# A change to a kernel

A Trainium2 kernel in raw Bass. Each change is traced through the code before it is run; then its result is given, and at the end why.

## The inputs

From the reference program:

~~~python
D_MODEL = 1024
BATCH = 1
SEQ = 512
DEPTH = 1
GRID_W = 64
CTX_LEN = 256
DN_HEADS = 4
DN_DK = 128
DN_DV = 128
DN_QK = DN_HEADS * DN_DK
DN_WIDTH = DN_HEADS * DN_DV
DN_CONV_DIM = 2 * DN_QK + DN_WIDTH
SHORT_CONV = 7
CHUNK = 64
CF_CH = 512
CF_K = 31
D_MIX = DN_WIDTH + CF_CH
OFF_Z = DN_CONV_DIM
OFF_BA = OFF_Z + DN_WIDTH
OFF_CF = OFF_BA + 4 * DN_HEADS
D_IN = OFF_CF + 2 * CF_CH
N_EXPERTS = 64
TOP_K = 6
N_GROUPS = 8
TOPK_GROUPS = 4
D_EXPERT = 256
D_SHARED = 256
ROUTED_SCALE = 2.5
MOE_BLOCK = 128
EPS = 1e-6
DEPTH_2 = 2
HEAD_DIM = 64
D_MIX_2 = D_MODEL
N_GH = 4
GROUP_W = N_GH * HEAD_DIM
IDX_HEADS = 8
IDX_DIM = 64
TOPK_MAX = 256
RET_THETA = 10000.0
GLA_DK = HEAD_DIM // 2
GLA_RANK = 16
GLA_TAU = 16.0
DIFF_DK = HEAD_DIM // 2
ROPE_THETA = 500000.0
ROPE_FRAC = 4
D_FF = 4 * D_MODEL
Q_BLOCK = 128
NEG_INF = -1e30
IN_COLS = sum(IN_SPLITS)
_drawn_inputs = setup_inputs
def setup_inputs(seed=0):
    out = dict(first_inputs(seed))
    for name, value in second_inputs(seed + 1).items():
        if name != "x":
            out[name + "_2"] = value
    return out
def setup_inputs(seed=0):
    import zlib
    import numpy as np
    out = dict(_drawn_inputs(seed))
    spreads = {}
    factors = {'c_ctx': 3.892,
     'dn_norm_g': 2.672,
     'cf_ln_g': 2.974,
     'cf_ln_b': 3.465,
     'attn_pre_g_2': 2.794,
     'attn_post_g_2': 5.723,
     'mlp_pre_g_2': 5.631,
     'mlp_post_g_2': 5.83,
     'gla_ba_2': 5.307,
     'lam_q1_2': 5.341,
     'lam_k1_2': 4.022,
     'lam_q2_2': 8.0,
     'lam_k2_2': 6.051,
     'head_norm_g_2': 5.362}
    for name, (base, spread) in spreads.items():
        noise = np.random.default_rng([zlib.crc32(name.encode()), seed]).standard_normal(out[name].shape)
        drawn = base * np.exp(spread * noise) if base else spread * noise
        out[name] = jnp.asarray(drawn.astype(out[name].dtype))
    for name, factor in factors.items():
        out[name] = (out[name] * factor).astype(out[name].dtype)
    return out
~~~

## The kernel

This version passes the check below. Parts that the changes do not touch are left out, as marked.

~~~python
from contextlib import ExitStack
import math
import numpy as np
import concourse.bass as bass
from concourse import mybir
F32 = mybir.dt.float32
I32 = mybir.dt.int32
U32 = mybir.dt.uint32
ACT = mybir.ActivationFunctionType
ALU = mybir.AluOpType
AX = mybir.AxisListType
P = 128
T = 512
NT = T // P
D = 1024
KD = D // P
# ... lines 17 to 30 left out
        self.sem = nc.alloc_semaphore(name)
        ctx.sems.append(self.sem)
        self.n = self.base = 0
    def up(self, by=1):
        self.n += by
        return by
# ... lines 37 to 42 left out
        self.nc, self.banks, self.ident = nc, banks, ident
        self.turned, self.copied = Signal(ctx, nc, name + "_turned"), Signal(ctx, nc, name + "_copied")
    def pe(self, blocks):
        n = self.turned.n
        if n >= len(self.banks):
            self.nc.tensor.wait_ge(self.copied.sem, n - len(self.banks) + 1)
        for src, bank_cols in blocks:
            mm = self.nc.tensor.transpose(self.banks[n % len(self.banks)][0:src.shape[1], bank_cols], src,
                                          self.ident[0:src.shape[0], 0:src.shape[0]])
        mm.then_inc(self.turned.sem, self.turned.up())
# ... lines 53 to 60 left out
        self.bank, self.ones, self.out = bank, ones, out
        self.halves = [(w.rearrange("(k p) n -> p k n", p=P)[:, :, c:c + self.HALF], cond)
                       for w, cond in jobs for c in range(0, w.shape[1], self.HALF)]
        self.tiles = len(self.halves) // 2
        self.loaded = [Signal(ctx, nc, f"{name}_loaded{r}") for r in range(len(slots))]
        self.step, self.scaled, self.reduced, self.copied = (
            Signal(ctx, nc, f"{name}_{s}") for s in ("step", "scaled", "reduced", "copied"))
        self.stored = [Signal(ctx, nc, f"{name}_stored{r}") for r in range(2)]
        self.given, self.product, self.copy = 0, 0, 0
# ... lines 70 to 108 left out
    def pe(self):
        n = self.product
        self.product += 1
        pe = self.nc.tensor
        pe.wait_ge(self.scaled.sem, 2 * (n + 1))
        if n >= 1:
            pe.wait_ge(self.copied.sem, n)
        pe.matmul(self.bank, self.ones, self.acc[n % 2], start=True, stop=True).then_inc(self.reduced.sem, self.reduced.up())
# ... lines 117 to 130 left out
class RowModulation:
# ... lines 132 to 136 left out
        self.tiles = len(self.parts)
        self.loaded = [Signal(ctx, nc, f"{name}_loaded{r}") for r in range(len(slots))]
        self.product, self.copied = Signal(ctx, nc, f"{name}_product"), Signal(ctx, nc, f"{name}_copied")
# ... lines 140 to 145 left out
    def pe(self, bank, half):
        n, pe, depth, width = self.product.n, self.nc.tensor, len(self.slots), self.COLS // self.GROUPS
        w, cond = self.slots[n % depth], self.parts[n][1]
        if half == 0:
            pe.wait_ge(self.loaded[n % depth].sem, 16 * (n // depth + 1))
            if n >= 1:
                pe.wait_ge(self.copied.sem, n)
        for k in range(half * KD // 2, (half + 1) * KD // 2):
            for g in range(self.GROUPS):
                mm = pe.matmul(bank[32 * g:32 * g + 1, 0:width], cond[:, k:k + 1], w[:, k, g * width:(g + 1) * width],
                               start=k == 0, stop=k == KD - 1)
        if half == 1:
            mm.then_inc(self.product.sem, self.product.up())
    def act(self, bank):
        n, act, width = self.copied.n, self.nc.scalar, self.COLS // self.GROUPS
        used = 32 * (self.GROUPS - 1) + 1
        act.wait_ge(self.product.sem, n + 1)
        if n >= 2:
            act.wait_ge(self.stored[n % 2].sem, 16 * (n // 2))
        act.activation(self.rows[n % 2][0:used, :], bank[0:used, 0:width], ACT.Copy).then_inc(self.copied.sem, self.copied.up())
# ... lines 166 to 168 left out
    def wait_stored(self, eng):
        for r in range(2):
            eng.wait_ge(self.stored[r].sem, 16 * (self.tiles // 2))
NC_ = 256
NCT = NC_ // P
TA = NC_ + T
NTA = TA // P
H1 = 4
TAPS = 7
PAD = TAPS // 2
A_COLS = (0, 512, 1024, 1536, 2048, 2064, 2576, 3088)
# ... lines 180 to 183 left out
V_MOD, V_GMIX, V_C, V_CC, V_CFB, V_CONV = 0, 16, 24, 32, 40, 44
# ... lines 185 to 187 left out
AK_ID, AK_TRI, AK_BLK, AK_HALF, AK_ONE, AK_EYE = (n * P for n in (0, 1, 3, 4, 6, 7))
# ... lines 189 to 212 left out
def mixers(nc, X, x_in, c, ctx_in, c_ctx, w_mod, b_mod, g_mix, w_in, w_out, conv_w, a_log, dt_bias, norm_g,
           cf_w, cf_b, cf_ln_g, cf_ln_b, c_2, mod_w_2, mod_later, consts):
    pe_, act_, dve_, pool_ = nc.tensor, nc.scalar, nc.vector, nc.gpsimd
    with Scope(nc) as ctx:
        def sb(name, cols, parts=P, dt=F32):
            return ctx.enter_context(nc.sbuf_tensor(f"{name}_a", [parts, cols], dt))
        def sig(name):
            return Signal(ctx, nc, f"{name}_a")
        CBW = TA + 4 * PAD
        COW = CBW - 2 * PAD
        AR = sb("arena", KD * TA + H1 * TA + 2 * CBW + 2 * COW)
        ring = sb("ring", 2 * 4096)
        K = sb("consts", AK_COLS)
        QK = sb("kT_qT", H1 * TA + H1 * T)
        TOK = sb("tok", 2 * NTA * 512)
        Z = sb("z", NT * 512)
        CFO = sb("cf_o", 8 * T + NT * 512)
        SQ = sb("squares", 2 * TA)
# ... lines 231 to 233 left out
        VR, VC = SQ, sb("vcols", 2 * P)
        MC = sb("modcols", 32)
        S = sb("small", 512)
        NG, LG, LB = sb("norm_g", P), sb("ln_g", 512), sb("ln_b", 512)
        PS = ctx.enter_context(nc.psum_tensor("ps_a", [P, 8, 512], F32))
        def part(tile, first, n, **k):
            v = tile[:, first:first + n]
            return v.rearrange("p (a b) -> p a b", **k) if k else v
        x3 = part(X, 0, NT * D, a=NT)
        c3 = part(Z, 0, NCT * D, a=NCT)
        xn = part(TOK, 0, NTA * D, a=NTA)
        hT = part(AR, 0, KD * TA, a=KD)
        vT = part(AR, KD * TA, H1 * TA, a=H1)
        o_ = (KD + H1) * TA
        cb = [part(AR, o_ + n * CBW, CBW) for n in range(2)]
        co = [part(AR, o_ + 2 * CBW + n * COW, COW) for n in range(2)]
        kT, qT = part(QK, 0, H1 * TA, a=H1), part(QK, H1 * TA, H1 * T, a=H1)
        ktok, vtok = part(TOK, 0, NTA * 512, a=NTA), part(TOK, NTA * 512, NTA * 512, a=NTA)
# ... lines 252 to 254 left out
        ident, ones = part(K, AK_ID, P), part(K, AK_ONE, P)
# ... lines 256 to 258 left out
        vc, vb = part(VC, 0, P), part(VC, P, P)
        mc = part(MC, 0, 32, b=2)
        ms, rs = S[:, 0:8], S[:, 8:16]
        COND = sb("cond", 48)
        cse_all, cse, cse2, csc, csc2 = COND[:, 0:24], COND[:, 0:16], COND[:, 16:24], COND[:, 24:40], COND[:, 40:48]
        csc_k = csc.rearrange("p (s k) -> p k s", s=2)
        own_v, own_a, own_g = sig("dve"), sig("act"), sig("pool")
        minus_half = S[:, 472:488]
        def heads4(a):
            return a.rearrange("p (h w) -> p h w", h=4)
        def rep(m, n=4):
            return m.rearrange("p (o w) -> p o w", o=1).to_broadcast([P, n, m.shape[1]])
        def cols(w, a, b):
# ... lines 272 to 281 stand in the diff
        taken, owed = [0], [False]
        def product(out, lhsT, rhs, start, stop):
            mm = pe_.matmul(out, lhsT, rhs, start=start, stop=stop)
            if owed[0]:
                owed[0] = False
                mm.then_inc(w_used.sem, w_used.up())
            return mm
        def slot(n):
            k, w = tiles[n].shape[1], tiles[n].shape[2]
# ... lines 291 to 296 stand in the diff
            n = taken[0]
            taken[0] += 1
            owed[0] = n > w_used.n
            pe_.wait_ge(w_loaded[slot_of[n]].sem, 16 * loads_of(n))
            return slot(n)
        ld_ident, ld_const, ld_x, ld_ctx, ld_vec, ld_gate, ld_bc = (sig(n) for n in ("ld_ident", "ld_const", "ld_x", "ld_ctx", "ld_vec", "ld_gate", "ld_bc"))
# ... lines 303 to 305 left out
        dtb, alog = S[:, 48:56], S[:, 56:64]
        def loads_sp(sp):
            sp.dma_start(K[:, AK_ID:AK_TRI], consts[:, AK_ID:AK_TRI]).then_inc(ld_ident.sem, ld_ident.up(16))
            sp.dma_start(x3, x_in.rearrange("(t p) d -> p t d", p=P)).then_inc(ld_x.sem, ld_x.up(16))
            sp.dma_start(c3, ctx_in.rearrange("(t p) d -> p t d", p=P)).then_inc(ld_ctx.sem, ld_ctx.up(16))
        def loads_act(act):
# ... lines 312 to 314 left out
            for r, src in ((V_MOD, b_mod[0:D]), (V_MOD + 8, b_mod[D:2 * D]), (V_GMIX, g_mix), (V_C, c), (V_CC, c_ctx), (V_CFB, cf_b)):
# ... lines 316 to 326 left out
        vec_turned, vec_cols, silu_e, silu = sig("vec_turned"), sig("vec_cols"), sig("silu_e"), sig("silu")
        ps_zero = sig("ps_zero")
        def cond_pe():
            pe_.wait_ge(ld_ident.sem, 16)
            pe_.wait_ge(ld_vec.sem, 16 * N_VEC)
            pe_.transpose(PS[:, 0, 0:P], VR[:, 0:P], ident)
            pe_.transpose(PS[:, 0, P:P + CB2 + 8], VR[0:CB2 + 8, P:2 * P], ident[0:CB2 + 8, 0:CB2 + 8]).then_inc(vec_turned.sem, vec_turned.up())
        def cond_act():
            act_.wait_ge(vec_cols.sem, 1)
# ... lines 336 to 342 stand in the diff
            dve_.tensor_scalar(cse_all, cse_all, 1.0, None, ALU.add).then_inc(own_v.sem, own_v.up())
            dve_.wait_ge(own_v.sem, own_v.n)
            dve_.reciprocal(cse_all, cse_all).then_inc(own_v.sem, own_v.up())
            dve_.wait_ge(own_v.sem, own_v.n)
            dve_.tensor_tensor(csc, cse, vc[:, V_C:V_C + 16], ALU.mult).then_inc(silu.sem, silu.up())
# ... lines 348 to 415 stand in the diff
        BEFORE_STATE = 0
        def later_halves(s):
            if s == 0:
# ... lines 419 to 423 left out
        p_mm, p_ev, cb_zero, conv, conv_silu = sig("p_mm"), sig("p_ev"), sig("cb_zero"), sig("conv"), sig("conv_silu")
        X0 = NC_ + 2 * PAD
        def spans(n):
# ... lines 427 to 444 stand in the diff
        def proj_act():
            def silu_of(n):
                act_.wait_ge(conv.sem, n + 1)
                b = co[n % 2]
                if n < 8:
                    act_.activation(dst(n)[:, 0:NC_], b[:, 0:NC_], ACT.Silu)
                    act_.activation(dst(n)[:, NC_:TA], b[:, X0:X0 + T], ACT.Silu).then_inc(conv_silu.sem, conv_silu.up())
# ... lines 452 to 471 stand in the diff
                    dve_.wait_ge(conv_silu.sem, n - 1)
                a = spans(n)
                b, o = cb[n % 2], co[n % 2][:, a:COW]
                chunk = (4 + n) % 12 if n < 8 else n - 8
                for j in range(TAPS):
                    tap = vc[:, V_CONV + 12 * j + chunk:V_CONV + 12 * j + chunk + 1]
                    src = b[:, a + j:COW + j]
                    if j == 0:
                        ins = dve_.tensor_scalar(o, src, tap, None, ALU.mult)
                    else:
                        ins = dve_.scalar_tensor_tensor(o, src, tap, o, ALU.mult, ALU.add)
                    signal = conv if j == TAPS - 1 else own_v
                    ins.then_inc(signal.sem, signal.up())
                    dve_.wait_ge(signal.sem, signal.n)
        z_mm, z_ev, ba_mm, ba_ev, cg_mm, ca_mm, cf_ev = (sig(n) for n in ("z_mm", "z_ev", "ba_mm", "ba_ev", "cg_mm", "ca_mm", "cf_ev"))
        ba_row, ba_rows, BAR = sig("ba_row"), sig("ba_rows"), SQ[:, 0:NC_]
        def glu_pe(signal, free):
            w = take()
            for cch in range(4):
                if free is not None:
                    pe_.wait_ge(free.sem, cch + 1)
                for k in range(KD):
                    mm = product(PS[:, 4 + cch, :], w[:, k, cch * P:(cch + 1) * P], hT[:, k, NC_:TA], start=k == 0, stop=k == KD - 1)
                mm.then_inc(signal.sem, signal.up())
        def ba_pe():
            w = take()
            pe_.wait_ge(l_ev.sem, 12)
            for k in range(KD):
                for j in range(NTA // 2):
                    mm = product(PS[32 * j:32 * j + 16, 0, 0:NC_], w[:, k, :], hT[:, k, j * NC_:(j + 1) * NC_], start=k == 0, stop=k == KD - 1)
            mm.then_inc(ba_mm.sem, ba_mm.up())
        def ba_turn_pe():
            pe_.wait_ge(ba_row.sem, 1)
            for half in range(2):
                mm = pe_.transpose(PS[:, 1, half * P:half * P + 80], BAR[0:80, half * P:(half + 1) * P], ident[0:80, 0:80])
            mm.then_inc(ba_rows.sem, ba_rows.up())
        def z_pe():
            w = take()
            for t in range(NT):
# ... lines 511 to 514 left out
                for k in range(KD):
                    mm = product(PS[:, 2 + t % 2, :], hT[:, k, NC_ + t * P:NC_ + (t + 1) * P], w[:, k, :], start=k == 0, stop=k == KD - 1)
                mm.then_inc(z_mm.sem, z_mm.up())
        def glu_act():
            for cch in range(4):
                act_.wait_ge(cg_mm.sem, 1 + cch)
                act_.activation(cy[:, cch, :], PS[:, 4 + cch, :], ACT.Sigmoid).then_inc(cf_ev.sem, cf_ev.up())
        def ba_act():
            act_.wait_ge(ba_mm.sem, 1)
            act_.activation(BAR[0:80, :], PS[0:80, 0, 0:NC_], ACT.Copy).then_inc(ba_row.sem, ba_row.up())
        def ba_rows_act():
            act_.wait_ge(ba_rows.sem, 1)
            ba_s = S[:, 64:160].rearrange("p (s d c) -> p s d c", s=NTA, d=2)
            for half in range(2):
                src = PS[:, 1, half * P:half * P + 96].rearrange("p (j c) -> p j c", c=32)[:, :, 0:8]
                act_.activation(ba_s[:, half::2, 0, :], src, ACT.Copy).then_inc(ba_ev.sem, ba_ev.up())
            for step in range(NTA):
                t = TILE_AT[1][step]
                at = t % 2 * P + t // 2 * 32 + 8
                act_.activation(ba_s[:, step, 1, :], PS[:, 1, at:at + 8], ACT.Copy).then_inc(ba_ev.sem, ba_ev.up())
# ... lines 535 to 539 left out
        def cf_product_dve(cch):
            dve_.wait_ge(cf_ev.sem, cch + 1)
            dve_.wait_ge(ca_mm.sem, cch + 1)
            y = cy[:, cch, :]
            dve_.tensor_tensor(y, y, PS[:, 4 + cch, :], ALU.mult).then_inc(cf_read.sem, cf_read.up())
            dve_.wait_ge(cf_read.sem, cf_read.n)
        def cf_conv_dve(cch):
            y, o = cy[:, cch, :], cc[:, cch, :]
            mid = GROWS - 1
            dve_.tensor_scalar(o, y, vb[:, mid * 4 + cch:mid * 4 + cch + 1], vc[:, V_CFB + cch:V_CFB + cch + 1], ALU.mult, ALU.add).then_inc(own_v.sem, own_v.up())
# ... lines 550 to 565 left out
        def squares_act():
            for m in range(8):
                act_.wait_ge(conv_silu.sem, m + 1 if m < 4 else m + 5)
                act_.activation(sqb[m], vec_of(m)[0], ACT.Square).then_inc(l_sq.sem, l_sq.up())
        def l2_act():
            for n in range(2):
                for m in range(4 * n, 4 * n + 4):
                    act_.wait_ge(l_mm.sem, m + 1)
                    _, pieces, bank = vec_of(m)
                    for j, (a, b) in enumerate(pieces):
                        act_.activation(sqb[m][:, a:b], PS[:, bank + j, 0:b - a], ACT.Ln, bias=EPS).then_inc(l_ev.sem, l_ev.up())
                act_.wait_ge(l_ev.sem, l_ev.n)
                act_.activation(sq_all[n], sq_all[n], ACT.Exp, scale=-0.5,
                                bias=0.0 if n == 0 else -0.5 * float(np.log(P))).then_inc(l_rs.sem, l_rs.up())
# ... lines 580 to 1049 left out
        def cf_copy_act():
            for t in range(NT):
                b = cfturn.bank(act_)
                act_.activation(cft[:, t, :], b, ACT.Copy, accum_out=mu[:, t:t + 1]).then_inc(cfturn.copied.sem, cfturn.copied.up())
        def cf_square_act():
            act_.wait_ge(cf_sum.sem, 1)
            for t in range(NT):
                act_.activation(cc[:, t, :], cft[:, t, :], ACT.Square, bias=mu[:, t:t + 1], accum_out=vr[:, t:t + 1]).then_inc(cf_sq.sem, cf_sq.up())
        def cf_root_act():
            act_.wait_ge(cf_sq.sem, NT)
            act_.activation(vr, vr, ACT.Ln, scale=1.0 / 512, bias=EPS).then_inc(own_a.sem, own_a.up())
            act_.wait_ge(own_a.sem, own_a.n)
            act_.activation(vr, vr, ACT.Exp, scale=-0.5).then_inc(cf_rs.sem, cf_rs.up())
# ... lines 1063 to 1099 left out
        def heads_dve():
# ... lines 1101 to 1110 left out
            for t in range(NT):
                for half in range(2):
                    c_ = slice(half * 512, (half + 1) * 512)
# ... lines 1114 to 1116 left out
                    dve_.tensor_tensor(tmp, PS[:, n % 4, :], GB[:, c_], ALU.mult).then_inc(own_v.sem, own_v.up())
                    dve_.wait_ge(own_v.sem, own_v.n)
                    dve_.tensor_tensor(x3[:, t, c_], x3[:, t, c_], tmp, ALU.add).then_inc(w_fin.sem, w_fin.up())
        def heads_out_act(k):
            turn = cturn_h if k >= 4 else dturn_h
            b = turn.bank(act_)
            act_.activation(heT[:, k, :], b, ACT.Copy).then_inc(turn.copied.sem, turn.copied.up())
        def heads_turn_pe(k):
            turn, src = (cturn_h, cft) if k >= 4 else (dturn_h, o3)
            turn.pe([(src[:, t, (k % 4) * P:(k % 4 + 1) * P], slice(t * P, (t + 1) * P)) for t in range(NT)])
# ... lines 1127 to 1139 left out
        def heads_pe():
            w = [take(), None]
            pe_.wait_ge(w_loaded[slot_of[taken[0]]].sem, 16 * loads_of(taken[0]))
            w[1] = slot(taken[0])
            def out_pe(n, k):
                t, half, c = n // 2, n % 2, (k + 4) % KD
                return product(PS[:, n % 4, :], heT[:, c, t * P:(t + 1) * P], w[c // 4][:, c % 4, half * 512:(half + 1) * 512],
# ... lines 1147 to 1159 left out
                    mm = out_pe(n, k)
                mm.then_inc(w_mm.sem, w_mm.up())
        block = ctx.enter_context(nc.Block())
        @block.sync
# ... lines 1164 to 1170 stand in the diff
                    later.load(sp, 0)
                    sp.wait_ge(z_mm.sem, NT)
                    for m in range(1, later.tiles):
# ... lines 1174 to 1180 stand in the diff
            for dst, src in ((GB, mod_later[0:D]), (GBB, b_mod[2 * D:3 * D])):
                sp.dma_start(dst[:, :], src.rearrange("(a n) -> a n", a=1).to_broadcast([P, D])).then_inc(ld_gate.sem, ld_gate.up(16))
        @block.gpsimd
        def _(pool):
            root_pool()
            heads_pool()
# ... lines 1187 to 1194 stand in the diff
            glu_pe(ca_mm, cf_ev)
            ba_pe()
            turn_kv_pe()
            ba_turn_pe()
            z_pe()
            delta_pe()
            heads_pe()
# ... lines 1202 to 1211 stand in the diff
            l2_act()
            ba_act()
            turned_kv_act()
            ba_rows_act()
# ... lines 1216 to 1219 left out
            z_act((2, 3))
            delta_act()
            heads_act()
            later.wait_stored(act)
# ... lines 1224 to 1232 stand in the diff
                cf_product_dve(cch)
                cf_conv_dve(cch)
            cf_product_dve(2)
            cf_product_dve(3)
# ... lines 1237 to 1247 left out
N_BIG, LOOPED, UNROLL, N_EARLY = 16, 2, 2, 3
EMPTY = 65536
N_PAIR = (NE - N_BIG) // 2
N_OVER = 32
N_HUGE = 2
N_STATIC = N_PAIR + N_BIG + N_HUGE - LOOPED
FIRST_OVER = N_PAIR + N_BIG + N_HUGE
# ... lines 1255 to 1258 left out
BK_ID, BK_STRICT, BK_ONES, BK_TOK, BK_IOTA = 0, P, 2 * P, 3 * P, 3 * P + NT
# ... lines 1260 to 1264 left out
def moe_constants():
# ... lines 1266 to 1276 left out
    first = np.maximum(N_EARLY - np.arange(NE), 0) * 1024.0
    c[0, BK_EARLY:BK_EARLY + NE] = first
    c[0:NE, BK_FIRST] = first
# ... lines 1280 to 1282 left out
def moe(nc, X, mod, b_mod, g_ffn, router_w, router_bias, w_gate, w_up, w_down, s_gate, s_up, s_down,
        g_final, consts, XN, tile_src, tile_dst, tile_loaded, first_vectors, vectors_loaded, unit, first_rs):
    pe_, act_, dve_, pool_ = nc.tensor, nc.scalar, nc.vector, nc.gpsimd
    h_rows = nc.dram_tensor("h_rows", [T, D], F32).ap()
    y_rows = nc.dram_tensor("y_rows", [T * 8, D], F32).ap()
    with Scope(nc) as ctx:
        def sb(name, cols, parts=P, dt=F32):
            return ctx.enter_context(nc.sbuf_tensor(f"{name}_m", [parts, cols], dt))
        def sig(name):
            return Signal(ctx, nc, f"{name}_m")
        HT = sb("hT", KD * T)
# ... lines 1294 to 1299 left out
        K = sb("consts", BK_COLS)
        VR, VC, MC = sb("vrows", P), sb("vcols", 64), sb("modcols", 16)
        S = sb("small", 64)
        SA, AT = sb("silu", 2 * DE), sb("aT", 2 * DE)
# ... lines 1304 to 1312 left out
        IDX, IDY = sb("index", RING_IO, dt=I32), sb("indexy", RING_IO, dt=I32)
        CI = sb("passes", CI_OVER + N_OVER, dt=I32)
        CF = sb("passesf", 4 + N_OVER)
        CB = sb("ranks", 16)
        OR, M2 = sb("order", NE), sb("rank_rows", 3 * NE + N_OVER + 1)
# ... lines 1318 to 1321 left out
        PS = ctx.enter_context(nc.psum_tensor("ps_m", [P, 8, 512], F32))
        x3 = X[:, :].rearrange("p (t d) -> p t d", t=NT)
        sh3 = SH[:, :].rearrange("p (t d) -> p t d", t=NT)
        xn = XN[:, :].rearrange("p (t d) -> p t d", t=NT)
        SQV = HT[:, 2 * D:4 * D]
        hT = HT[:, :].rearrange("p (k t) -> p k t", k=KD)
        rw = RW[:, :].rearrange("p (k e) -> p k e", k=KD)
        ident, strict, ones = K[:, BK_ID:BK_ID + P], K[:, BK_STRICT:BK_STRICT + P], K[:, BK_ONES:BK_ONES + P]
        ms, rs = S[:, 0:8], S[:, 8:12]
        minus_half = S[:, 40:44]
        own_v, own_a, own_g = sig("dve"), sig("act"), sig("pool")
# ... lines 1333 to 1341 left out
        vec_turned, vec_cols, mod_cols, gb_ready = sig("vec_turned"), sig("vec_cols"), sig("mod_cols"), sig("gb_ready")
        def vec_pe():
            pe_.wait_ge(ld_const.sem, 16)
            pe_.wait_ge(ld_vec.sem, 16 * 3)
            pe_.transpose(PS[:, 0, 0:40], VR[0:40, :], ident[0:40, 0:40]).then_inc(vec_turned.sem, vec_turned.up())
        def mod_dve():
            dve_.wait_ge(vec_turned.sem, 1)
            dve_.tensor_copy(VC[:, 0:40], PS[:, 0, 0:40]).then_inc(vec_cols.sem, vec_cols.up())
            dve_.wait_ge(vec_cols.sem, 1)
            dve_.tensor_tensor(MC[:, :], VC[:, 24:40], VC[:, 0:16], ALU.add).then_inc(own_v.sem, own_v.up())
            dve_.wait_ge(own_v.sem, own_v.n)
            dve_.scalar_tensor_tensor(MC[:, 8:16], MC[:, 8:16], 1.0, VC[:, 16:24], ALU.add, ALU.mult).then_inc(mod_cols.sem, mod_cols.up())
# ... lines 1354 to 1356 left out
        sq, rs_s, xn_s, fin_sq, fin_rs = sig("sq"), sig("rs"), sig("xn"), sig("fin_sq"), sig("fin_rs")
# ... lines 1358 to 1362 left out
        def norm_act():
            for t in range(2):
                act_.activation(HT[:, t * D:(t + 1) * D], x3[:, t, :], ACT.Square, accum_out=ms[:, t:t + 1]).then_inc(sq.sem, sq.up())
            act_.wait_ge(rs_s.sem, 1)
            for t in range(2, NT):
                act_.activation(xn[:, t, :], x3[:, t, :], ACT.Copy, scale=rs[:, t:t + 1]).then_inc(xn_a.sem, xn_a.up())
            act_.wait_ge(mod_cols.sem, 1)
            for k in range(1, KD, 2):
                bank = oturn.bank(act_)
                act_.activation(hT[:, k, :], bank, ACT.Identity, scale=MC[:, 8 + k:9 + k], bias=MC[:, k:k + 1]).then_inc(oturn.copied.sem, oturn.copied.up())
# ... lines 1373 to 1386 left out
        def norm_dve():
            dve_.wait_ge(rs_s.sem, 1)
            for t in range(2):
                dve_.tensor_scalar(xn[:, t, :], x3[:, t, :], rs[:, t:t + 1], None, ALU.mult).then_inc(xn_s.sem, xn_s.up())
            dve_.wait_ge(mod_cols.sem, 1)
            for k in range(0, KD, 2):
                bank = eturn.bank(dve_)
                dve_.tensor_scalar(hT[:, k, :], bank, MC[:, 8 + k:9 + k], MC[:, k:k + 1], ALU.mult, ALU.add).then_inc(eturn.copied.sem, eturn.copied.up())
# ... lines 1395 to 1478 left out
        cnt, above_n, ties, rank, big, cap, base, tmp, extra, nob, upto, jump, before, huge, behind = [CB[0:NE, n:n + 1] for n in range(15)]
        order_p = PS[:, 6, 64:64 + NE]
        base_row, cap_row, jump_row = [RS[:, n * NE:(n + 1) * NE].rearrange("p (o e) -> p o e", o=1).to_broadcast([P, NT, NE]) for n in range(3)]
        def ranks_dve():
# ... lines 1483 to 1489 left out
            V.scalar_tensor_tensor(JK[0:NE, NE:2 * NE], PS[0:NE, 0, 0:NE], cnt, K[0:NE, BK_ELOWER:BK_ELOWER + NE], ALU.is_equal, ALU.mult,
                                   accum_out=ties).then_inc(own_v.sem, own_v.up())
# ... lines 1492 to 1679 left out
        def single_passes(r):
            both = N_EARLY <= r < N_EARLY + N_HUGE
            first = N_PAIR + r + min(max(r - N_EARLY, 0), N_HUGE)
# ... lines 1683 to 1768 left out
        def pool_blocks():
# ... lines 1770 to 1800 left out
            first = FIRST_OVER - LOOPED
# ... lines 1802 to 2015 left out
        def combine_dve():
# ... lines 2017 to 2021 left out
            def scale(t):
# ... lines 2023 to 2030 left out
            for t in range(NT):
# ... lines 2032 to 2038 left out
                for half in range(2):
                    cols = slice(half * 512, (half + 1) * 512)
# ... lines 2041 to 2061 left out
        def combine_act():
            def next_square(t):
                act_.wait_ge(final_s.sem, t + 1)
                act_.activation(HT[:, t * D:(t + 1) * D], x3[:, t, :], ACT.Square, scale=1.0 / math.sqrt(D),
                                accum_out=nrm_ms[:, t:t + 1]).then_inc(nrm_sq.sem, nrm_sq.up())
# ... lines 2067 to 2086 left out
        def _(sp):
            def cols(w, a, b):
                return w.rearrange("(k p) n -> p k n", p=P)[:, :, a:b]
# ... lines 2090 to 2168 left out
PW = sum(b - a for a, b in SEGS)
# ... lines 2170 to 2210 left out
def layers(nc, X, x_out, c_2, positions, mods, next_mod_w, params, consts, first_ring, first_loaded, unit, VR, ld_vec, first_rs):
    pe_, act_, dve_, pool_ = nc.tensor, nc.scalar, nc.vector, nc.gpsimd
    NL = len(params)
    with Scope(nc) as ctx:
        signals = []
        def sb(name, cols, parts=P, dt=F32):
            return ctx.enter_context(nc.sbuf_tensor(f"{name}_l", [parts, cols], dt))
        def sig(name):
            signals.append(Signal(ctx, nc, f"{name}_l"))
            return signals[-1]
        HT = sb("hT", KD * T)
        AR = sb("arena", PW * NT + 12 * T)
        ring = sb("ring", (RING - 1) * 8 * 512)
        PN = sb("pT_notsel", 4096)
        SM = sb("work", 2048)
        K = sb("consts", K_COLS)
        GR = sb("gates", D)
        CS = sb("cossin", 2 * NT * NFREQ)
        VC = sb("vcols", R_ALL)
        MC = sb("modcols", 32)
        GL = sb("gla", 3 * T)
        S = sb("small", 304)
# ... lines 2233 to 2236 left out
        PS = ctx.enter_context(nc.psum_tensor("ps_l", [P, 8, 512], F32))
        x3 = X[:, :].rearrange("p (t d) -> p t d", t=NT)
        hT = HT[:, :].rearrange("p (k t) -> p k t", k=KD)
        proj = AR[:, 0:PW * NT].rearrange("p (t c) -> p t c", t=NT)
        TB = AR[:, PW * NT:PW * NT + 12 * T].rearrange("p (b t) -> p b t", b=12)
        xn = PN[:, :].rearrange("p (t d) -> p t d", t=NT)
# ... lines 2243 to 2249 left out
        ident = unit[:, :]
# ... lines 2251 to 2272 left out
        own_v = own_dve[0]
        def cols(w, a, b):
            return w.rearrange("(k p) n -> p k n", p=P)[:, :, a:b]
# ... lines 2276 to 2285 left out
        tiles = [t for p in params for t in tiles_of(p)]
# ... lines 2287 to 2289 left out
        w_used = sig("w_used")
# ... lines 2291 to 2296 left out
        def take(hold=False):
            n = taken[0]
            taken[0] += 1
            if not hold:
                owed[0] = n - w_used.n
            pe_.wait_ge(w_loaded[n % RING].sem, 16 * (n // RING + 1))
            return slot(n)
        def product(out, lhsT, rhs, start, stop, **group):
            mm = pe_.matmul(out, lhsT, rhs, start=start, stop=stop, **group)
            if owed[0]:
                owed[0] -= 1
                mm.then_inc(w_used.sem, w_used.up())
            return mm
# ... lines 2310 to 2335 left out
        vec_turned, vec_cols, silu_e, silu = sig("vec_turned"), sig("vec_cols"), sig("silu_e"), sig("silu")
        mod_cols, gates_ready = sig("mod_cols"), sig("gates_ready")
# ... lines 2338 to 2426 left out
        class Normed:
# ... lines 2428 to 2431 left out
            def squares(self, t, ready=None, value=None):
                if ready is not None:
                    act_.wait_ge(ready.sem, value)
                act_.activation(SM[:, 1024:2048], x3[:, t, :], ACT.Square, scale=1.0 / math.sqrt(D),
                                accum_out=ms_n[:, t:t + 1]).then_inc(self.sq.sem, self.sq.up())
# ... lines 2437 to 2446 left out
            def pe(self, t):
                pe_.wait_ge(self.xn.sem, self.xn.at(t + 1))
                for half in range(2):
                    for k in range(4):
                        c = (4 * half + k) * P
                        mm = pe_.transpose(PS[:, 2 * t + half, k * P:(k + 1) * P], xn[:, t, c:c + P], ident)
                    mm.then_inc(self.turned.sem, self.turned.up())
            def low_act(self, t):
                act_.wait_ge(mod_cols.sem, mod_cols.at(2))
                act_.wait_ge(self.turned.sem, self.turned.at(2 * t + 1))
                for k in range(4):
                    act_.activation(hT[:, k, t * P:(t + 1) * P], PS[:, 2 * t, k * P:(k + 1) * P], ACT.Identity,
                                    scale=MC[:, self.scale + k:self.scale + k + 1], bias=MC[:, self.shift + k:self.shift + k + 1]).then_inc(self.low.sem, self.low.up())
# ... lines 2460 to 2468 left out
        class Back:
# ... lines 2470 to 2480 left out
            def squares(self, t):
                act_.wait_ge(self.mm.sem, self.mm.at(t + 1))
                for half in range(2):
                    n = 2 * t + half
                    act_.activation(SM[:, half * 512:half * 512 + 512], PS[:, n, :], ACT.Square, scale=1.0 / math.sqrt(D),
                                    accum_out=ms_b[:, n:n + 1]).then_inc(self.sq.sem, self.sq.up())
# ... lines 2487 to 3912 left out
def program(nc, a, out, consts_a, consts_b, consts_c):
    with ExitStack() as ctx:
        X = ctx.enter_context(nc.sbuf_tensor("x", [P, NT * D], F32))
# ... lines 3916 to 3926 left out
        unit = ctx.enter_context(nc.sbuf_tensor("unit", [P, P], F32))
# ... lines 3928 to 3930 left out
        first_tile = params[0]["w_in"].rearrange("(k p) n -> p k n", p=P)[:, :, SEGS[0][0]:SEGS[0][1]]
# ... lines 3932 to 3949 left out
~~~

## The check

Each version is built for the chip and then run in the instruction-level simulator with its race detector on. The run must end, and the outputs must be finite and agree with the reference within bounds. A version can fail by a data race, a semaphore race, a deadlock, NaN or inf, wrong values, a read of memory that it has not written, or a refusal by the build. The simulator fills memory that was never written with NaN and refuses most reads of bytes that still belong to an earlier tile.

## Change 1, to the kernel above

~~~diff
--- before.py
+++ after.py
@@ -272,10 +272,13 @@
             return w.rearrange("(k p) n -> p k n", p=P)[:, :, a:b]
         W_Q, W_K, W_V, W_Z, W_BA, W_CA, W_CG = range(7)
         order = (W_K, W_V, W_Q, W_CG, W_CA, W_BA, W_Z)
-        tiles = [cols(w_mod, t * 512, (t + 1) * 512) for t in range(4)]
-        tiles += [cols(w_in, A_COLS[n], A_COLS[n + 1]) for n in order]
+        MOD_SCALE, MOD_SHIFT = (2, 3), (0, 1)
+        FIRST_IN = len(MOD_SCALE)
+        inputs = [cols(w_in, A_COLS[n], A_COLS[n + 1]) for n in order]
+        tiles = [cols(w_mod, t * 512, (t + 1) * 512) for t in MOD_SCALE] + inputs[:1]
+        tiles += [cols(w_mod, t * 512, (t + 1) * 512) for t in MOD_SHIFT] + inputs[1:]
         tiles += [w_out[m * 512:(m + 1) * 512, :].rearrange("(k p) n -> p k n", p=P) for m in range(2)]
-        slot_of = [2, 3, 4, 1] + [n % 2 for n in range(len(tiles) - 4)]
+        slot_of = [4, 1, 0, 2, 3] + [(n + 1) % 2 for n in range(len(tiles) - 5)]
         before = [max([m for m in range(n) if slot_of[m] == slot_of[n]], default=None) for n in range(len(tiles))]
         w_loaded = [sig(f"w_loaded{r}") for r in range(5)]
         w_used = sig("w_used")
@@ -291,6 +294,8 @@
             r = slot_of[n]
             tile = (ring[:, 0:4096], ring[:, 4096:8192], QK[:, 0:4096], CFO[:, 0:4096], AR[:, KD * TA:KD * TA + 4096])[r]
             return tile[:, 0:k * w].rearrange("p (k n) -> p k n", k=k)
+        def free_at(n):
+            return n + 1 if n != FIRST_IN else n + 1 + len(MOD_SHIFT)
         def loads_of(n):
             return slot_of[:n + 1].count(slot_of[n])
         def take():
@@ -336,7 +341,7 @@
             act_.activation(cse2, vb[:, CB2:CB2 + 8], ACT.Exp, scale=-1.0)
             act_.activation(cse, vc[:, V_C:V_C + 16], ACT.Exp, scale=-1.0).then_inc(silu_e.sem, silu_e.up())
         def cond_dve():
-            dve_.memset(PS[:, 4:8, 0:P], 0.0).then_inc(ps_zero.sem, ps_zero.up())
+            dve_.memset(PS[:, 1, :], 0.0).then_inc(ps_zero.sem, ps_zero.up())
             dve_.wait_ge(vec_turned.sem, 1)
             dve_.tensor_copy(VC[:, 0:P + CB2 + 8], PS[:, 0, 0:P + CB2 + 8]).then_inc(vec_cols.sem, vec_cols.up())
             dve_.wait_ge(silu_e.sem, 1)
@@ -348,68 +353,100 @@
             dve_.tensor_tensor(csc2, cse2, vb[:, CB2:CB2 + 8], ALU.mult).then_inc(silu.sem, silu.up())
         mod_mm, mod_rows, mod_turned, mod_cols = sig("mod_mm"), sig("mod_rows"), sig("mod_turned"), sig("mod_cols")
         MR = part(CFO, 8 * T, NT * 512)
-        def mod_pe():
-            pe_.wait_ge(silu.sem, 1)
-            pe_.wait_ge(ps_zero.sem, 1)
-            for t in range(4):
-                w = take()
-                for k in range(KD):
-                    for g in range(4):
-                        mm = product(PS[32 * g:32 * g + 2, 4 + t, 0:P], csc_k[:, k, :], w[:, k, g * P:(g + 1) * P], start=k == 0, stop=k == KD - 1)
-                mm.then_inc(mod_mm.sem, mod_mm.up())
-            for t in range(4):
-                pe_.wait_ge(mod_rows.sem, t + 1)
-                mm = pe_.transpose(PS[:, 1, t * P:t * P + 98], MR[0:98, t * P:(t + 1) * P], ident[0:98, 0:98])
+        def mod_tile_pe(t):
+            w = take()
+            for k in range(KD):
+                for g in range(4):
+                    mm = product(PS[32 * g:32 * g + 2, 1, t * P:(t + 1) * P], csc_k[:, k, :], w[:, k, g * P:(g + 1) * P], start=k == 0, stop=k == KD - 1)
+            mm.then_inc(mod_mm.sem, mod_mm.up())
+        def mod_turn_pe(ts):
+            for t in ts:
+                n = (MOD_SCALE + MOD_SHIFT).index(t)
+                pe_.wait_ge(mod_rows.sem, n + 1)
+                mm = pe_.transpose(PS[:, 0, t * P:t * P + 98], MR[0:98, t * P:(t + 1) * P], ident[0:98, 0:98])
             mm.then_inc(mod_turned.sem, mod_turned.up())
-        def mod_act():
-            for t in range(4):
-                act_.wait_ge(mod_mm.sem, t + 1)
-                act_.activation(MR[0:98, t * P:(t + 1) * P], PS[0:98, 4 + t, 0:P], ACT.Copy).then_inc(mod_rows.sem, mod_rows.up())
-        def mod_dve():
+        def mod_act(ts):
+            for t in ts:
+                n = (MOD_SCALE + MOD_SHIFT).index(t)
+                act_.wait_ge(mod_mm.sem, n + 1)
+                act_.activation(MR[0:98, t * P:(t + 1) * P], PS[0:98, 1, t * P:(t + 1) * P], ACT.Copy).then_inc(mod_rows.sem, mod_rows.up())
+        mod_ps = PS[:, 0, :].rearrange("p (a b) -> p a b", b=32)[:, :, 0:2]
+        def vec_pair(first):
+            return vc[:, first:first + 8].rearrange("p (a b) -> p a b", b=1).to_broadcast([P, 8, 2])
+        def scale_dve():
             dve_.wait_ge(mod_turned.sem, 1)
-            ps = PS[:, 1, :].rearrange("p (a b) -> p a b", b=32)[:, :, 0:2]
-            b16 = vc[:, V_MOD:V_MOD + 16].rearrange("p (a b) -> p a b", b=1).to_broadcast([P, 16, 2])
-            g8 = vc[:, V_GMIX:V_GMIX + 8].rearrange("p (a b) -> p a b", b=1).to_broadcast([P, 8, 2])
-            dve_.tensor_tensor(mc, ps, b16, ALU.add).then_inc(own_v.sem, own_v.up())
-            dve_.wait_ge(own_v.sem, own_v.n)
-            dve_.scalar_tensor_tensor(mc[:, 8:16, :], mc[:, 8:16, :], 1.0, g8, ALU.add, ALU.mult).then_inc(mod_cols.sem, mod_cols.up())
-        sq, rs_s, xn_s = sig("sq"), sig("rs"), sig("xn")
+            dve_.tensor_tensor(mc[:, 8:16, :], mod_ps[:, 8:16, :], vec_pair(V_MOD + 8), ALU.add).then_inc(own_v.sem, own_v.up())
+            dve_.wait_ge(own_v.sem, own_v.n)
+            dve_.scalar_tensor_tensor(mc[:, 8:16, :], mc[:, 8:16, :], 1.0, vec_pair(V_GMIX), ALU.add, ALU.mult).then_inc(mod_cols.sem, mod_cols.up())
+        def shift_dve():
+            dve_.wait_ge(mod_turned.sem, 2)
+            dve_.tensor_tensor(mc[:, 0:8, :], mod_ps[:, 0:8, :], vec_pair(V_MOD), ALU.add).then_inc(mod_cols.sem, mod_cols.up())
+            dve_.wait_ge(mod_cols.sem, 2)
+            dve_.wait_ge(first_x.sem, 1)
+            for k in range(KD):
+                x = hT[:, k, NC_:TA]
+                dve_.tensor_scalar(x, x, mc[:, k, 0:1], None, ALU.add).then_inc(x_shifted.sem, x_shifted.up())
+        def shift_act():
+            act_.wait_ge(mod_cols.sem, 2)
+            act_.wait_ge(first_c.sem, 1)
+            for k in range(KD):
+                c_ = hT[:, k, 0:NC_]
+                act_.activation(c_, c_, ACT.Identity, bias=mc[:, k, 1:2]).then_inc(c_shifted.sem, c_shifted.up())
+        sq, c_sq, rs_s, x_norm, c_norm = sig("sq"), sig("c_sq"), sig("rs"), sig("xn"), sig("cn")
+        x_scaled, c_scaled, x_shifted, c_shifted, first_x, first_c = (
+            sig(n) for n in ("x_scaled", "c_scaled", "x_shifted", "c_shifted", "first_x", "first_c"))
         xturn = Turn(nc, ctx, "xturn_a", [PS[:, b, :] for b in (6, 7)], ident)
         cturn = Turn(nc, ctx, "cturn_a", [PS[:, b, :] for b in (4, 5)], ident)
-        def square_act():
-            act_.wait_ge(ld_ctx.sem, 16)
+        def squares_x_act(tiles_):
             act_.wait_ge(ld_x.sem, 16)
-            for t in range(NTA):
-                src = c3[:, t, :] if t < NCT else x3[:, t - NCT, :]
-                act_.activation(AR[:, t * D:(t + 1) * D], src, ACT.Square, accum_out=ms[:, t:t + 1]).then_inc(sq.sem, sq.up())
+            for t in tiles_:
+                act_.activation(AR[:, (NCT + t) * D:(NCT + t + 1) * D], x3[:, t, :], ACT.Square,
+                                accum_out=ms[:, NCT + t:NCT + t + 1]).then_inc(sq.sem, sq.up())
+        def squares_c_dve():
+            dve_.wait_ge(ld_ctx.sem, 16)
+            for t in range(NCT):
+                dve_.tensor_tensor_reduce(AR[:, t * D:(t + 1) * D], c3[:, t, :], c3[:, t, :], 1.0, 0.0, ALU.mult, ALU.add,
+                                          ms[:, t:t + 1]).then_inc(c_sq.sem, c_sq.up())
         def root_pool():
             pool_.memset(minus_half, -0.5).then_inc(own_g.sem, own_g.up())
-            pool_.wait_ge(sq.sem, NTA)
+            pool_.wait_ge(c_sq.sem, NCT)
+            pool_.wait_ge(sq.sem, NT)
             pool_.tensor_scalar(rs[:, 0:NTA], ms[:, 0:NTA], 1.0 / D, EPS, ALU.mult, ALU.add).then_inc(own_g.sem, own_g.up())
             pool_.wait_ge(own_g.sem, own_g.n)
             pool_.tensor_tensor(rs[:, 0:NTA], rs[:, 0:NTA], minus_half[:, 0:NTA], ALU.pow).then_inc(rs_s.sem, rs_s.up())
-        def norm_act():
-            act_.wait_ge(mod_cols.sem, 1)
+        def norm_c_act():
+            act_.wait_ge(rs_s.sem, 1)
+            for t in range(NCT):
+                act_.activation(xn[:, t, :], c3[:, t, :], ACT.Copy, scale=rs[:, t:t + 1]).then_inc(c_norm.sem, c_norm.up())
+        def norm_x_dve():
+            dve_.wait_ge(rs_s.sem, 1)
+            for t in range(NT):
+                dve_.tensor_scalar(xn[:, NCT + t, :], x3[:, t, :], rs[:, NCT + t:NCT + t + 1], None, ALU.mult).then_inc(x_norm.sem, x_norm.up())
+        def turned_act():
             for k in range(KD):
                 bank = cturn.bank(act_)
-                act_.activation(hT[:, k, 0:NC_], bank[:, 0:NC_], ACT.Identity, scale=mc[:, 8 + k, 1:2], bias=mc[:, k, 1:2]).then_inc(cturn.copied.sem, cturn.copied.up())
-        def norm_dve():
-            dve_.wait_ge(rs_s.sem, 1)
-            for t in range(NTA):
-                src = c3[:, t, :] if t < NCT else x3[:, t - NCT, :]
-                dve_.tensor_scalar(xn[:, t, :], src, rs[:, t:t + 1], None, ALU.mult).then_inc(xn_s.sem, xn_s.up())
+                act_.activation(hT[:, k, 0:NC_], bank[:, 0:NC_], ACT.Copy).then_inc(cturn.copied.sem, cturn.copied.up())
         def turned_dve():
-            dve_.wait_ge(mod_cols.sem, 1)
             for k in range(KD):
                 bank = xturn.bank(dve_)
-                dve_.tensor_scalar(hT[:, k, NC_:TA], bank, mc[:, 8 + k, 0:1], mc[:, k, 0:1], ALU.mult, ALU.add).then_inc(xturn.copied.sem, xturn.copied.up())
+                dve_.tensor_copy(hT[:, k, NC_:TA], bank).then_inc(xturn.copied.sem, xturn.copied.up())
+        def scaled_dve():
+            dve_.wait_ge(xturn.copied.sem, KD)
+            for k in range(KD):
+                x = hT[:, k, NC_:TA]
+                dve_.tensor_scalar(x, x, mc[:, 8 + k, 0:1], None, ALU.mult).then_inc(x_scaled.sem, x_scaled.up())
+        def scaled_act():
+            act_.wait_ge(mod_cols.sem, 1)
+            act_.wait_ge(cturn.copied.sem, KD)
+            for k in range(KD):
+                c_ = hT[:, k, 0:NC_]
+                act_.activation(c_, c_, ACT.Copy, scale=mc[:, 8 + k, 1:2]).then_inc(c_scaled.sem, c_scaled.up())
         def norm_pe():
-            pe_.wait_ge(xn_s.sem, NTA)
+            pe_.wait_ge(x_norm.sem, NT)
+            pe_.wait_ge(c_norm.sem, NCT)
             for k in range(KD):
+                xturn.pe([(xn[:, NCT + t, k * P:(k + 1) * P], slice(t * P, (t + 1) * P)) for t in range(NT)])
                 cturn.pe([(xn[:, t, k * P:(k + 1) * P], slice(t * P, (t + 1) * P)) for t in range(NCT)])
-                xturn.pe([(xn[:, NCT + t, k * P:(k + 1) * P], slice(t * P, (t + 1) * P)) for t in range(NT)])
-            pe_.wait_ge(xturn.copied.sem, KD)
-            pe_.wait_ge(cturn.copied.sem, KD)
         later = RowModulation(nc, ctx, "later_a", [(w_mod[:, 2 * D:6 * D], csc[:, 0:8]), (mod_w_2, csc2)],
                            [ring[:, r * 4096:(r + 1) * 4096].rearrange("p (k n) -> p k n", k=KD) for r in (1, 0)],
                            [SQ[:, 1088 + r * P:1088 + (r + 1) * P] for r in range(2)], mod_later)
@@ -427,18 +464,48 @@
             return X0 if n >= 8 else 0
         def copies(n):
             return 2 * (n + 1) if n < 8 else n + 9
+        bias_mm, bias_ev = sig("bias_mm"), sig("bias_ev")
+        first_bias = S[:, 488:490]
+        X_BANK, C_BANK = (2, 0), (3, 1)
+        BIAS_BANK = 6
+        def proj_x_pe(n, w):
+            cch = n % 4
+            if n >= 2:
+                pe_.wait_ge(p_ev.sem, copies(n - 2))
+            for k in range(KD):
+                if n < 2:
+                    ready = (x_scaled, x_shifted)[n]
+                    pe_.wait_ge(ready.sem, k + 1)
+                mm = product(PS[:, X_BANK[n % 2], :], w[:, k, cch * P:(cch + 1) * P], hT[:, k, NC_:TA], start=k == 0, stop=k == KD - 1)
+            return mm
+        def proj_c_pe(n, w, ks=range(KD)):
+            cch = n % 4
+            for k in ks:
+                if n < 2:
+                    ready = (c_scaled, c_shifted)[n]
+                    pe_.wait_ge(ready.sem, k + 1)
+                mm = product(PS[:, C_BANK[n % 2], 0:NC_], w[:, k, cch * P:(cch + 1) * P], hT[:, k, 0:NC_], start=k == 0, stop=k == KD - 1)
+            return mm
+        def proj_first_pe(w):
+            proj_x_pe(0, w).then_inc(first_x.sem, first_x.up())
+            for t in MOD_SHIFT:
+                mod_tile_pe(t)
+            proj_c_pe(0, w, range(0, KD // 2))
+            mod_turn_pe(MOD_SHIFT)
+            proj_c_pe(0, w, range(KD // 2, KD)).then_inc(first_c.sem, first_c.up())
+            pe_.wait_ge(mod_cols.sem, 2)
+            for k in range(KD):
+                mm = pe_.matmul(PS[:, BIAS_BANK, 0:2], w[:, k, 0:P], mc[:, k, :], start=k == 0, stop=k == KD - 1)
+            mm.then_inc(bias_mm.sem, bias_mm.up())
         def proj_pe():
-            for n in range(12):
+            w = take()
+            proj_first_pe(w)
+            for n in range(1, 12):
                 if n % 4 == 0:
                     w = take()
-                cch = n % 4
-                if n >= 2:
-                    pe_.wait_ge(p_ev.sem, copies(n - 2))
-                for k in range(KD):
-                    mm = product(PS[:, (n % 2) * 2, :], w[:, k, cch * P:(cch + 1) * P], hT[:, k, NC_:TA], start=k == 0, stop=k == KD - 1)
+                mm = proj_x_pe(n, w)
                 if n < 8:
-                    for k in range(KD):
-                        mm = product(PS[:, (n % 2) * 2 + 1, 0:NC_], w[:, k, cch * P:(cch + 1) * P], hT[:, k, 0:NC_], start=k == 0, stop=k == KD - 1)
+                    mm = proj_c_pe(n, w)
                 mm.then_inc(p_mm.sem, p_mm.up())
         def dst(n):
             return (kT, vT, qT)[n // 4][:, n % 4, :]
@@ -452,20 +519,30 @@
                 else:
                     act_.activation(dst(n), b[:, X0:X0 + T], ACT.Silu).then_inc(conv_silu.sem, conv_silu.up())
             act_.wait_ge(cb_zero.sem, 2)
+            act_.wait_ge(bias_mm.sem, 1)
+            act_.activation(first_bias, PS[:, BIAS_BANK, 0:2], ACT.Copy).then_inc(bias_ev.sem, bias_ev.up())
+            act_.wait_ge(bias_ev.sem, 1)
             for n in range(12):
-                act_.wait_ge(p_mm.sem, n + 1)
+                if n >= 1:
+                    act_.wait_ge(p_mm.sem, n)
                 if n >= 2:
                     act_.wait_ge(conv.sem, n - 1)
-                b = cb[n % 2]
-                act_.activation(b[:, X0 + PAD:X0 + PAD + T], PS[:, (n % 2) * 2, :], ACT.Copy).then_inc(p_ev.sem, p_ev.up())
-                if n < 8:
-                    act_.activation(b[:, PAD:PAD + NC_], PS[:, (n % 2) * 2 + 1, 0:NC_], ACT.Copy).then_inc(p_ev.sem, p_ev.up())
+                x_to, c_to = cb[n % 2][:, X0 + PAD:X0 + PAD + T], cb[n % 2][:, PAD:PAD + NC_]
+                x_from, c_from = PS[:, X_BANK[n % 2], :], PS[:, C_BANK[n % 2], 0:NC_]
+                if n == 0:
+                    act_.activation(x_to, x_from, ACT.Identity, bias=first_bias[:, 0:1]).then_inc(p_ev.sem, p_ev.up())
+                    act_.activation(c_to, c_from, ACT.Identity, bias=first_bias[:, 1:2]).then_inc(p_ev.sem, p_ev.up())
+                else:
+                    act_.activation(x_to, x_from, ACT.Copy).then_inc(p_ev.sem, p_ev.up())
+                    if n < 8:
+                        act_.activation(c_to, c_from, ACT.Copy).then_inc(p_ev.sem, p_ev.up())
                 if n >= 1:
                     silu_of(n - 1)
             silu_of(11)
-        def proj_dve():
+        def conv_zero_dve():
             for n in range(2):
                 dve_.memset(cb[n], 0.0).then_inc(cb_zero.sem, cb_zero.up())
+        def proj_dve():
             for n in range(12):
                 dve_.wait_ge(p_ev.sem, copies(n))
                 if n >= 2:
@@ -1164,7 +1241,7 @@
         def _(sp):
             loads_sp(sp)
             for n in range(len(tiles)):
-                if n == 4:
+                if n == FIRST_IN + 1 + len(MOD_SHIFT):
                     sp.dma_start(K[:, AK_TRI:AK_COLS], consts[:, AK_TRI:AK_COLS]).then_inc(ld_const.sem, ld_const.up(16))
                 if n == len(tiles) - 2:
                     sp.wait_ge(w_used.sem, 10)
@@ -1174,7 +1251,7 @@
                         later.load(sp, m)
                     sp.wait_ge(later.product.sem, later.tiles)
                 if before[n] is not None and n < len(tiles) - 2:
-                    sp.wait_ge(w_used.sem, before[n] + 1)
+                    sp.wait_ge(w_used.sem, free_at(before[n]))
                 sp.dma_start(slot(n), tiles[n]).then_inc(w_loaded[slot_of[n]].sem, w_loaded[slot_of[n]].up(16))
             for r in range(2):
                 sp.wait_ge(later.stored[r].sem, 16)
@@ -1187,8 +1264,10 @@
         @block.tensor
         def _(pe):
             cond_pe()
-            mod_pe()
+            mod_tile_pe(MOD_SCALE[0])
             norm_pe()
+            mod_tile_pe(MOD_SCALE[1])
+            mod_turn_pe(MOD_SCALE)
             proj_pe()
             glu_pe(cg_mm, None)
             l2_pe()
@@ -1202,10 +1281,16 @@
         @block.scalar
         def _(act):
             loads_act(act)
+            squares_x_act((0, 1))
             cond_act()
-            square_act()
-            mod_act()
-            norm_act()
+            squares_x_act((2, 3))
+            norm_c_act()
+            mod_act(MOD_SCALE[:1])
+            turned_act()
+            mod_act(MOD_SCALE[1:])
+            scaled_act()
+            mod_act(MOD_SHIFT)
+            shift_act()
             proj_act()
             squares_act()
             glu_act()
@@ -1224,9 +1309,13 @@
         @block.vector
         def _(dve):
             cond_dve()
-            norm_dve()
-            mod_dve()
+            squares_c_dve()
+            norm_x_dve()
             turned_dve()
+            scale_dve()
+            scaled_dve()
+            conv_zero_dve()
+            shift_dve()
             proj_dve()
             l2_dve()
             for cch in range(2):
~~~

### Trace

1. Hunks in order.
 - Tile list: order becomes scale 2, scale 3, W_K, shift 0, shift 1, W_V, W_Q, CG, CA, BA, Z, two w_out; slots 4,1,0,2,3 then 1,0,1,0,1,0,1,0.
 - `free_at` added: index 2 gives 5, any other n gives n+1.
 - `cond_dve`: the memset moves from banks 4 to 7 to `PS[:, 1, :]`, still signalling `ps_zero`.
 - Modulation: `mod_pe` becomes `mod_tile_pe` (bank 1) and `mod_turn_pe` (bank 0). Norm becomes square, normalise, turn, scale, shift, with new signals; `squares_c_dve` is new on VectorE.
 - Projection: `proj_x_pe` uses banks 2,0; `proj_c_pe` 3,1; bias matmul uses bank 6 into `S[:, 488:490]`.
 - `proj_act`: `p_mm` wait becomes n for n>=1; bias copied first. `conv_zero_dve` split out.
 - SP: constant load at n==5; slot waits use `free_at`.
 - Tensor, scalar and vector blocks reordered.

2. Slot accounting. `owed[0] = n > w_used.n` makes the first product of tile n raise `w_used` to n. take 0: no increment. take 1: w_used 1. take 2 (W_K): 2. takes 3 and 4 (shifts): 3 and 4, while W_K is still used by `proj_c_pe`. take 5 (W_V): 5, after all W_K matmuls and the bias matmuls in program order. SP loads tile 5 at `free_at(1)`=2, tile 6 at `free_at(2)`=5, tile 7 at 6. The 13-tile length is unchanged, so `w_used` 10 before the w_out stage still means tile 9 is finished. The counts hold.

3. Overlap of slot 4 (AR 6144..10240) with the arena. Squares use AR 0..6144, below it. `vT` begins at 6144, `cb[0]` at 9216, `cb[1]` at 9996. Do the memsets of `cb` run under scale tile 2? On VectorE `conv_zero_dve` follows `scale_dve`, whose `dve_.wait_ge(mod_turned.sem, 1)` follows `mod_rows` 2, which follows `mod_mm` 2. That wait closes it.

4. Removed waits. The old `mod_pe` opened with `pe_.wait_ge(silu.sem, 1)` and `pe_.wait_ge(ps_zero.sem, 1)`. Where do they stand now? `mod_tile_pe` begins with `w = take()`, which only does `pe_.wait_ge(w_loaded[slot_of[n]].sem, 16 * loads_of(n))`. The tensor block is `cond_pe()` then `mod_tile_pe(MOD_SCALE[0])`. `cond_pe` waits for `ld_ident` and `ld_vec` and then raises `vec_turned`; it waits for nothing from VectorE. `product` adds no wait.

5. Follow the operands. `csc_k` is a view of `csc`, written by VectorE in `dve_.tensor_tensor(csc, cse, ..., ALU.mult)`. That runs after `vec_turned`, the `vec_cols` copy, two ScalarE Exp passes, an add and a reciprocal. TensorE's first matmul, t=2, k=0, g=0, takes `csc_k[:, 0, :]` as stationary operand with only slot 4's load count 16 before it. Does the load stand behind `silu`? SP runs `loads_sp(sp)` and, for n=0 with `before[0]` None, issues the DMA without a wait. So no chain leads from the `csc` write to the matmul: two engines access the same SBUF bytes, one writing, unordered. The x and ctx loads issued earlier on SP make it likely that `csc` is ready in time, but that is timing. The Trainium skill's architecture page states that engines run in parallel and synchronise only through semaphores, and that unsynchronised access to one memory is a hazard.

6. The second lost wait. `dve_.memset(PS[:, 1, :], 0.0)` against the same matmul writing `PS[0:2, 1, 256:384]` is unordered too: `ps_zero` has no waiter in the new TensorE path. The memset precedes VectorE's wait on `vec_turned`, yet nothing runs from its completion to TensorE. If it came late it would also erase sums. The skill's PSUM page reports that a TensorE write and a VectorE access to one bank and quadrant together raise a collision. Later waits (`c_norm`, `x_norm`) do order tile 3, but only after tile 2's matmuls have issued.

7. Bank 1 between tiles. Tile 3 against ScalarE's read of tile 2: `norm_pe` runs `cturn.pe`, whose wait reaches copied 6, and `turned_act` follows `mod_act(MOD_SCALE[:1])` on ScalarE's strict FIFO; that closes it. Shift tiles: `proj_first_pe` runs `mod_tile_pe(0)` and `mod_tile_pe(1)` back to back. `mod_act(MOD_SHIFT)` can start at `mod_mm` 3 and read `PS[0:98, 1, 0:128]` while TensorE writes columns 128 to 256 of the same bank and quadrants. take 4 waits only for slot 3's load. No wait on `mod_rows` 3 lies between them, so this is a further possible bank conflict.

8. Bank 0. The `vec` read by VectorE precedes `mod_turn_pe(MOD_SCALE)`, through `x_norm`. The shift turn comes after `x_scaled` 8, which follows `scale_dve` on VectorE's queue. Projection n=1 waits for `x_shifted`, behind `shift_dve`'s read. Closed. Bank 6 for the bias comes behind `mod_cols` 2, after `xturn.copied` 8. Closed.

9. Deadlock question. `shift_dve` waits for `first_x`, raised after `proj_x_pe(0)`, which needs `x_scaled` from before `shift_dve`. `shift_act` waits for `first_c`, which needs `mod_rows` 3 and 4 from `mod_act(MOD_SHIFT)` before it, and `c_scaled`. `proj_act` then waits for `bias_mm`, needing only `mod_cols` 2. `p_mm` counts from n=1, so the wait at n is n. No cycle.

10. Arithmetic: the first K chunk is projected from scaled but unshifted columns, and `W_K^T * shift` is added as bias. Shifting `hT` in place waits for `first_x` and `first_c`. `mc[:, k, :]` has x in column 0 and context in column 1, matching `first_bias`. Values would be right if ordered.

11. Weighing. The missing `silu` and `ps_zero` waits meet the very first modulation matmul and hold on every schedule, since they are absent orderings. The shift-tile bank conflict comes later. A read of unwritten `csc` would need the weight load to arrive before the condition chain, which is less likely given the earlier loads on SP. The forecast is a data race reported between VectorE and TensorE on `csc` or bank 1.

Verdict before the run: it fails with a data race (chance of passing: 4 in 100).

### Result

The version failed with a data race.

~~~text
PsumBankConflict: PSUM bank conflict (core 0): PE WRITE(ps_a) and the earlier DVE WRITE(ps_a) both use PSUM bank 1, partitions 0-31, and nothing orders them: the earlier instruction is DVE instruction #1 and engine PE is only synchronized with DVE instructions through #0.
Prior Instruction I-4225 : DVE Memset out=[dt.float32@ps_a_set+512:[[4096, 128], [1, 512]]] mode=Const constant=0  update:S[ps_zero_a]++1
Current Instruction I-143 :  PE Matmult wait:S[w_loaded4_a]>=16 out=[dt.float32@ps_a_set+768:[[4096, 2], [1, 128]]] in=[dt.float32@arena_a_set+6144:[[12324, 128], [1, 128]], dt.float32@cond_a_set+24:[[48, 128], [8, 2]]] start_tensor_calc=True stop_tensor_calc=False tile_size=(128, 32) tile_position=(0, 0) 
~~~

## Trying a fix

Steps 4 and 6 found this: I-4225 is the `ps_zero` memset, I-143 the first tile-2 matmul on bank 1. Step 5's `csc` and step 7's shift tiles need waits too. The same slip stands in `scaled_dve`: it reads `mc` without the `mod_cols` wait `turned_dve` lost.

~~~diff
--- before.py
+++ after.py
@@ -355,4 +355,7 @@
         MR = part(CFO, 8 * T, NT * 512)
         def mod_tile_pe(t):
+            n = (MOD_SCALE + MOD_SHIFT).index(t)
+            if n >= 1:
+                pe_.wait_ge(mod_rows.sem, n)
             w = take()
             for k in range(KD):
@@ -432,4 +435,5 @@
                 dve_.tensor_copy(hT[:, k, NC_:TA], bank).then_inc(xturn.copied.sem, xturn.copied.up())
         def scaled_dve():
+            dve_.wait_ge(mod_cols.sem, 1)
             dve_.wait_ge(xturn.copied.sem, KD)
             for k in range(KD):
@@ -1265,4 +1269,6 @@
         def _(pe):
             cond_pe()
+            pe_.wait_ge(silu.sem, 1)
+            pe_.wait_ge(ps_zero.sem, 1)
             mod_tile_pe(MOD_SCALE[0])
             norm_pe()
~~~

TensorE now starts behind the memset and `csc`, and each later modulation tile waits for ScalarE's copy of the previous one. `scaled_dve` waits for its scale column. No cycle follows: `mod_rows` 3 needs only `mod_mm` 3, `mod_cols` 1 and `cturn.copied` 8, all raised before shift tile 1. The risk is a hidden fault in left-out lines, such as another user of `S[:, 488:490]` or of a changed bank; the printed orderings and load counts hold. Chance of passing: 82 in 100.

The patched version passed the check.

The run confirms that the four added waits together remove the reported conflict and bring out no other fault; the version was not run on a chip. Neither the `csc` and `mod_cols` waits nor the `mod_rows` wait was tested alone. The patch cures the fault and keeps the change's order. It gives up the overlap of shift tile 1's matmuls with ScalarE's copy of shift tile 0. For n=1 and n=2 the `mod_rows` wait repeats an order that already stood.

## Why change 1 failed

The Trainium skill's architecture page gives the rule: engines synchronise only through semaphores. The two waits at the head of the old `mod_pe` protected the first matmul, and a bank of its own for each tile, `PS[..., 4 + t, 0:P]`, kept ScalarE's copy apart from the next tile's matmuls.

`scaled_dve` had a second fault, which no run names. Queue order does not make one VectorE instruction's result visible to the next: the skill's Vector page measured a `[P,1]` scalar operand read stale without a wait. The old `turned_dve` opened with `dve_.wait_ge(mod_cols.sem, 1)`.

The skill's PSUM page reports errors and dropped writes when two engines meet in one bank and quadrant, so a chip is exposed too, depending on timing; not run.

The trace in hindsight. The forecast was right, and by the true cause: step 4 found the deleted waits and step 6 the memset pair that the run reported. Among the deciding steps, 4, 5 and 6 hold. Recounted: 6144, 9216, 9996, copied 6 and columns 256 to 384 all hold.

The trace missed one fault: `scaled_dve` reads `mc[:, 8 + k, 0:1]` as a scalar after `scale_dve` writes it, with no wait on `mod_cols`. The patched version adds that wait.

Step 7's second conflict holds in the code, but no run reported it. In the patched version shift tile 1 waits for `mod_rows` 3, so ScalarE's copy of shift tile 0 comes first. The first result settles the `ps_zero` doubt, not the `csc` one. No deciding step rested on left-out lines.

To carry over. When a change splits a function that opened with waits, check for each signal it waited on that some wait, on that signal or on one that follows it, still orders the first instruction using those bytes or that PSUM bank.
